# A change to a kernel

A Trainium2 kernel in raw Bass. Each change is traced through the code before it is run; then its result is given, and at the end why.

## The inputs

From the reference program:

~~~python
D_MODEL = 1024
BATCH = 1
SEQ = 256
DEPTH = 2
N_MIXERS = 2
RET_QK_DIM = 256
RET_HEADS = D_MODEL // RET_QK_DIM
RET_V_DIM = 2 * RET_QK_DIM
RET_QK = RET_HEADS * RET_QK_DIM
RET_V = RET_HEADS * RET_V_DIM
RET_CHUNK = 128
ROPE_BASE = 10000.0
DILATED_PAIRS = ((128, 1), (512, 4), (2048, 16))
ATT_GROUPS = 3
ATT_HEAD_DIM = 64
ATT_HEADS = D_MODEL // ATT_HEAD_DIM
ATT_GROUP_W = ATT_HEADS * ATT_HEAD_DIM
BAND_BLOCK = 128
NUM_BUCKETS = 32
MAX_DISTANCE = 2048
D_FF = ((8 * D_MODEL + 3 * 256 - 1) // (3 * 256)) * 256
DEEPNORM_ALPHA = (2 * DEPTH) ** 0.25
DEEPNORM_BETA = (8 * DEPTH) ** -0.25
LN_EPS = 1e-5
GN_EPS = 1e-5
GRID_W = 64
CTX_LEN = 256
N_EVEN = (DEPTH + 1) // 2
N_ODD = DEPTH // 2
C_HYENA = D_MODEL // 2
C_NA = D_MODEL - C_HYENA
NA_HEAD_DIM = 32
NA_HEADS = C_NA // NA_HEAD_DIM
NA_WIN_R = 8
NA_WIN_C = 16
NA_QB = 16
NA_BAND = NA_QB + NA_WIN_C
HYENA_ORDER = 2
HYENA_SHORT = 3
HYENA_EMB = 33
HYENA_BANDS = (HYENA_EMB - 1) // 2
HYENA_FILTER_HID = 64
def setup_inputs(seed=0):
    out = dict(first_inputs(seed))
    for name, value in second_inputs(seed + 1).items():
        if name != "x":
            out[name + "_2"] = value
    return out
def setup_inputs(seed=0):
    import zlib
    import numpy as np
    out = dict(_drawn_inputs(seed))
    spreads = {}
    factors = {'rel_bias': 2.976,
     'hy_f_b1_2': 2.698,
     'hy_f_b2_2': 2.713,
     'hy_f_freq_2': 8.0,
     'na_rpb_2': 2.863,
     'b_router_2': 2.837,
     'final_g_2': 8.535,
     'hy_short_b_2': 2.808}
    for name, (base, spread) in spreads.items():
        noise = np.random.default_rng([zlib.crc32(name.encode()), seed]).standard_normal(out[name].shape)
        drawn = base * np.exp(spread * noise) if base else spread * noise
        out[name] = __import__('jax').numpy.asarray(drawn.astype(out[name].dtype))
    for name, factor in factors.items():
        out[name] = (out[name] * factor).astype(out[name].dtype)
    return out
~~~

## The kernel

This version passes the check below. Parts that the changes do not touch are left out, as marked.

~~~python
from contextlib import ExitStack
import numpy as np
import concourse.bass as bass
from concourse import mybir
F32 = mybir.dt.float32
ALU = mybir.AluOpType
ACT = mybir.ActivationFunctionType
AX_X = mybir.AxisListType.X
P = 128
T = 256
TT = T // P
D = 1024
KD = D // P
# ... lines 14 to 20 left out
BANK = 512
NEG = -1.0e30
RH, RDK, RDV = 4, 256, 512
AG, AH, AHD = 3, 16, 64
# ... lines 25 to 28 left out
NH, NHD = 16, 32
# ... lines 30 to 32 left out
EXPERTS, FEXP = 8, 3584
# ... lines 34 to 75 left out
class Signal:
    def __init__(self, sem, stages, credits=0):
        self.sem = sem
        self.base = {}
        total = credits
        for name, count in stages:
            self.base[name] = total
            total += count
# ... lines 84 to 90 stand in the diff
TOKEN_BANK = (7, 7, 5, 7)
FORWARD_BANK = (5, 6, 5, 6)
BACK_BANK = (5, 6, 5, 5)
# ... lines 94 to 97 left out
def att_blocks(h):
    if h >= 12:
        return ()
    first = 9 * (h // 4 + 1) + (0, 3, 5, 7)[h % 4]
    return tuple(range(first, first + (3, 2, 2, 2)[h % 4]))
def build(nc, a, out):
    ctx = ExitStack()
    with ctx:
# ... lines 106 to 109 left out
        FR = mybir.dt.float32r
# ... lines 111 to 113 left out
        x_hi = sb("x_hi", [P, KD, T], FR)
        x_lo = sb("x_lo", [P, KD, T], FR)
        h_hi = sb("h_hi", [P, KD, T], FR)
        h_lo = sb("h_lo", [P, KD, T], FR)
        x_tok = sb("x_tok", [P, TT, D])
        work = sb("work", [P, TT, D])
# ... lines 120 to 128 left out
        mod = sb("mod", [P, 4, 24, 2])
        mod_a = sb("mod_a", [P, KD, 2])
        stat = sb("stat", [P, 64])
        router_w = sb("router_w", [P, KD, EXPERTS])
        router_b = sb("router_b", [P, EXPERTS])
        router_cols = sb("router_cols", [P, KD, 2 * EXPERTS], FR)
# ... lines 135 to 147 left out
        ps = ctx.enter_context(nc.psum_tensor("ps", [P, 8, BANK], F32))
        ident, rev, ones, tri, iota = (sq[:, i, :] for i in range(5))
# ... lines 150 to 159 left out
        def col(name, i, n=1):
            return cols[:, COL_AT[name] + i:COL_AT[name] + i + n]
# ... lines 162 to 171 left out
        def ada_acc(hl, j, ctx=0):
# ... lines 173 to 229 left out
        mod_tmp = hid[:, 0:2048].rearrange("p (k t) -> p k t", k=KD)
# ... lines 231 to 248 left out
        m_tok_hi = over_big("m_tok_hi", 4096, TT, D)
        m_tok_lo = over_big("m_tok_lo", 6144, TT, D)
# ... lines 251 to 253 left out
        gates_dram = nc.dram_tensor("gate_rows", [1, 4 * D], F32, kind="Internal").ap()
# ... lines 255 to 258 left out
        ada_step = sem("ada_step")
        ada_turned = sem("ada_turned")
        hi_ready = sem("hi_ready")
        split_ready = sem("split_ready")
        split_free = sem("split_free")
# ... lines 264 to 269 left out
        ln_in = sem("ln_in")
# ... lines 271 to 273 left out
        CUT = [("x0", 4), ("ret0", 4), ("ret1", 4), ("x1", 4), ("x2", 4), ("att", 4), ("x3", 4), ("m0", 4),
               ("mc", 4), ("hy", 4), ("nat", 2), ("m1", 4), ("m3", 4)]
        transposed = Signal(sem("transposed"), TR)
        fm_hi = Signal(sem("fm_hi"), CUT)
        fm_saved = Signal(sem("fm_saved"), CUT)
        x_kept = sem("x_kept")
        modulated = Signal(sem("modulated"), [("x1", 1), ("x3", 1), ("m0", 4), ("mc", 4), ("m1", 2), ("m2", 4), ("m3", 2)])
        act_modulated, mod_ready = sem("act_modulated"), sem("mod_ready")
# ... lines 282 to 287 left out
        x_summed = Signal(sem("x_summed"), [(n, 2) for n in ("mix", "ffn2", "fourier", "moe")])
        tile_summed = Signal(sem("tile_summed"), [(n, 1) for n in
                             ("ret_out", "ffn0", "att_out", "ffn1", "mix_out", "ffn2", "fourier")])
        acc_read = Signal(sem("acc_read"), [(n, 4) for n in
# ... lines 292 to 318 left out
        ada_saved = sem("ada_saved")
# ... lines 320 to 341 left out
        router_cut = sem("router_cut")
# ... lines 343 to 345 left out
        routed, route_exp = sem("routed"), sem("route_exp")
        route_var = sem("route_var")
        dve_step, act_step = sem("dve_step"), sem("act_step")
        def used(stage, n):
            return SPLIT + 2 * (FIRST_BLOCK[stage] + n) + 2
        block = ctx.enter_context(nc.Block())
        @block.sync
        def _(sp):
# ... lines 354 to 452 left out
            sp.dma_start(out[0:P, :], work[:, 0, :]).then_inc(out_done, 16)
            for half in range(2):
                c = slice(half * BANK, half * BANK + BANK)
                sp.wait_ge(x_ready.sem, x_ready.after("fin", 1 + half))
                sp.dma_start(out[P:2 * P, c], work[:, 1, c]).then_inc(out_done, 16)
            sp.wait_ge(out_done, 48)
        @block.gpsimd
        def _(pool):
# ... lines 461 to 470 left out
            def load_modulation(hl, first=0, end=12):
                for b in range(first, end):
                    n = 12 * hl + b
                    if n >= ADA_SLOTS:
                        pool.wait_ge(ada_used, n - ADA_SLOTS + 1)
                    c0 = (hl % 2) * 3 * D + b // 4 * D
                    k0 = 2 * (b % 4)
                    pool.dma_start(ada_raw[:, n % ADA_SLOTS, :, :], ada[:, hl // 2, k0:k0 + 2, c0:c0 + D]
                                   ).then_inc(ada_in[n % ADA_SLOTS], 16)
            def save_gate(hl):
# ... lines 481 to 487 stand in the diff
            def load_gate(hl, used_by):
                pool.wait_ge(*used_by)
                pool.dma_start(ln_gb[:, 0, :], gates_dram[0, hl * D:(hl + 1) * D].partition_broadcast(P)
                               ).then_inc(ln_in, 16)
                bias = a["b_ada_2"][hl // 2, (hl % 2) * 3072 + 2048:(hl % 2) * 3072 + 3072]
                pool.dma_start(ln_gb[:, 1, :], bias.partition_broadcast(P)).then_inc(ln_in, 16)
            def load_ln(n):
                if n == 2:
                    pool.wait_ge(x_ready.sem, x_ready.after("x2", 1))
                elif n:
                    pool.wait_ge(x_kept, 2 if n == 1 else 4)
                pool.dma_start(ln_gb[:, 0, :], a["ln_gain"][n // 2, n % 2, :].partition_broadcast(P)
                               ).then_inc(ln_in, 16)
                pool.dma_start(ln_gb[:, 1, :], a["ln_bias"][n // 2, n % 2, :].partition_broadcast(P)
                               ).then_inc(ln_in, 16)
# ... lines 503 to 520 left out
            pool.wait_ge(fm_saved.sem, fm_saved.after("att", 3))
# ... lines 522 to 534 left out
            pool.wait_ge(fm_saved.sem, fm_saved.after("mc", 3))
# ... lines 536 to 544 left out
            load_gate(0, (fm_saved.sem, fm_saved.after("nat", 1)))
            pool.dma_start(f_cs, a["fourier"][:, 0:4, :]).then_inc(aux["fourier_in"], 16)
            pool.dma_start(f_sin, a["fourier"][:, 4, :]).then_inc(aux["fourier_in"], 16)
            load_modulation(2, 0, ADA_SLOTS)
            load_gate(1, (x_summed.sem, x_summed.after("mix", 1)))
# ... lines 550 to 552 left out
            load_gate(2, (x_summed.sem, x_summed.after("ffn2", 1)))
            save_gate(3)
            load_gate(3, (x_summed.sem, x_summed.after("fourier", 1)))
            pool.dma_start(final_g, a["final_g_2"].partition_broadcast(P)).then_inc(aux["final_g"], 16)
        @block.tensor
        def _(pe):
            mm = nc.tensor.matmul
# ... lines 560 to 571 left out
            def x_all(k):
                return x_hi[:, k, :], x_lo[:, k, :]
# ... lines 574 to 588 left out
            def zero_products(n):
                for _ in range(n):
                    mm(ps[:, 7, :], m_zero[:, 0:P], m_zero, start=True, stop=True)
# ... lines 592 to 594 left out
            def tile_turned(stage, src, t):
                pe.wait_ge(x_ready.sem, x_ready.after(stage, t))
                for b in range(2):
                    for c in range(4):
                        last = nc.tensor.transpose(ps[:, 2 * t + b, c * P:(c + 1) * P],
                                                   src[:, t, (4 * b + c) * P:(4 * b + c + 1) * P], ident)
                    last.then_inc(transposed.sem, 1)
            def project_wide(stage, n, g, tiles, shift=0, after_quarter=None, banks=None, after_half=None, after_third=None):
# ... lines 603 to 608 left out
                for q in range(4):
                    hi, lo = (v.rearrange("p (k w) -> p k w", k=2) for v in half_block(stage, n + q // 2, q % 2))
                    for t, tile in enumerate(tiles):
                        for k in range(2):
                            kk = 2 * q + k
                            bank = 2 + (base + g + t + shift) % 6 if banks is None else banks[t]
# ... lines 615 to 645 left out
            def glu(stage, units, odd, tiles, lhs, at=HERE, per_item=0, after_first=None, in_second=None,
# ... lines 647 to 679 left out
                def turn(u, at, width=4):
# ... lines 681 to 754 left out
            def modulation(hl, stage, parts=range(24), unit=5, steps=None, bank=None):
                bank = 4 + hl % 2 if bank is None else bank
                pe.wait_ge(silu_done.sem, silu_done.after(stage, unit))
                pe.wait_ge(ada_step, steps or (40, 64, 88, 112)[hl])
                for f in parts:
                    c = slice(f % 8 * P, (f % 8 + 1) * P)
                    last = mm(ps[:, bank, 2 * f:2 * f + 1], ada_acc(hl, f // 8)[:, c], ones[:, 0:1],
                              start=True, stop=True)
                    if hl == 0 and f < 16:
                        last = mm(ps[:, bank, 2 * f + 1:2 * f + 2], ada_acc(hl, f // 8, 1)[:, c], ones[:, 0:1],
                                  start=True, stop=True)
                last.then_inc(ada_turned, 1)
# ... lines 767 to 790 left out
            def ret_values(h):
                pe.wait_ge(st_saved, h + 1)
                pe.wait_ge(proj_saved.sem, proj_saved.after("ret_in", 8 + 2 * h + 1))
                for t in range(TT):
# ... lines 795 to 797 left out
                    bank = 1 + u % 3
# ... lines 799 to 846 left out
            def att_block(n):
                part, bank = n % 9 // 3, 6 + n % 2
# ... lines 849 to 883 left out
            def att_mix(h, it):
# ... lines 885 to 889 left out
                both = psf[:, at:at + 2 * AHD].rearrange("p (a c) -> p a c", a=2)
# ... lines 891 to 1010 left out
            def modulated_input(stage):
                transposes(stage, work, KD, ready=stage)
# ... lines 1013 to 1124 left out
            def nat_mix(h, it):
# ... lines 1126 to 1129 left out
                both = psf[:, at:at + 2 * NHD].rearrange("p (a c) -> p a c", a=2)
# ... lines 1131 to 1166 left out
            pe.wait_ge(fm_saved.sem, fm_saved.after("hy", 3))
            wait_acc("mix_out")
            accumulate("mix_out", 0, x_tile, 0, True, False)
            pe.wait_ge(nat_scaled, TT)
            transposes("nat", work, 4, first_bank=6)
            accumulate("mix_out", 1, x_tile, 2, False, False)
            pe.wait_ge(fm_saved.sem, fm_saved.after("nat", 0))
            accumulate("mix_out", 2, x_tile, 4, False, False)
            pe.wait_ge(fm_saved.sem, fm_saved.after("nat", 1))
            accumulate_last("mix_out", 3, x_tile, 6)
            glu("ffn2", 5, True, TT, x_tile, src="m1", rows=work)
# ... lines 1178 to 1180 left out
            pe.wait_ge(ada_saved, 4)
            pe.wait_ge(gate_kept, 1)
            pe.wait_ge(aux["fourier_in"], 32)
            for g in range(4):
                pe.wait_ge(modulated.sem, modulated.after("m2", g))
# ... lines 1186 to 1193 left out
            for d in range(KD):
# ... lines 1195 to 1197 left out
                for part in range(2):
                    for t in range(TT):
# ... lines 1200 to 1202 left out
                        last = mm(ps[:, 4 + q, (d % 2) * T:(d % 2 + 1) * T], waves, turns,
# ... lines 1204 to 1206 left out
            wait_acc("fourier")
            for b in range(3):
                pe.wait_ge(proj_saved.sem, proj_saved.after("four_y", b))
# ... lines 1210 to 1229 stand in the diff
                        pe.wait_ge(m_tok_saved, q + 1)
                    for c in range(4):
                        k = 4 * (q % 2) + c
# ... lines 1233 to 1245 stand in the diff
            mm(ps[:, 4, 8:16], ones, m0, start=True, stop=False)
# ... lines 1247 to 1253 stand in the diff
                    for t in range(TT):
                        last = mm(psf[:, bank * BANK + k * P:bank * BANK + (k + 1) * P], src[:, t, k * P:(k + 1) * P], m_sel[:, t, :],
                                  start=t == 0, stop=t == TT - 1)
                last.then_inc(gathered, 1)
            def scatter(nth, stop=False):
                pe.wait_ge(yc_ready, nth + 1)
                for t in range(TT):
                    for half in range(2):
                        bank = (2, 3, 5, 7)[2 * t + half]
                        c = slice(half * 512, half * 512 + 512)
                        rows = m_selt[:, t * P:(t + 1) * P]
                        mm(ps[:, bank, :], rows, m_yc_hi[:, c], start=False, stop=False)
                        last = mm(ps[:, bank, :], rows, m_yc_lo[:, c], start=False, stop=stop)
# ... lines 1267 to 1306 left out
        def _(act):
            steps = [0]
            def link(ins):
                steps[0] += 1
                ins.then_inc(act_step, 1)
                act.wait_ge(act_step, steps[0])
            def ahead(stage, n, at=HERE, halves=(0, 1)):
                b = FIRST_BLOCK[stage] + n + AHEAD
                act.wait_ge(landed[SLOT_OF[b]],
                            at.plus(LANDING[b], 32 if b < FIRST_BLOCK["moe"] else 16, 112))
                for h in halves:
                    m = 2 * (b) + h
                    act.wait_ge(split_free, at.plus(m + 1, 12, 84))
                    nc.scalar.activation(w_hi[:, m % SPLIT, :], raw(SLOT_OF[b])[:, h * HALF:(h + 1) * HALF], ACT.Copy
                                         ).then_inc(hi_ready, 1)
            def save_fm(stage, n, first_bank=0, k0=0, hi=x_hi, rows=as_rows):
                for q in range(n):
                    act.wait_ge(transposed.sem, transposed.after(stage, q))
                    nc.scalar.activation(rows(hi[:, k0 + 2 * q:k0 + 2 * q + 2, :]),
                                         ps[:, first_bank + q % 4, :].rearrange("p (a i) -> p a i", i=P), ACT.Copy
                                         ).then_inc(fm_hi.sem, 1)
            def save_modulated(stage, hi=x_hi):
                for q in range(4):
                    act.wait_ge(modulated.sem, modulated.after(stage, q))
                    nc.scalar.activation(hi[:, 2 * q:2 * q + 2, :], mod_tmp[:, 2 * q:2 * q + 2, :], ACT.Copy
                                         ).then_inc(fm_hi.sem, 1)
            turns = [0]
            def tile_modulated(stage, t, b):
                q = 2 * t + b
                act.wait_ge(transposed.sem, transposed.after(stage, q))
                for i in range(4):
                    c = 4 * b + i
                    if stage in NORM_OF:
                        bias, scale = col("ln_b", 8 * NORM_OF[stage] + c), col("ln_g", 8 * NORM_OF[stage] + c)
                    else:
                        bias, scale = mod[:, int(stage[1]), c, 0:1], mod_a[:, c, 1:2]
                    ins = nc.scalar.activation(mod_tmp[:, c, t * P:(t + 1) * P], ps[:, q, i * P:(i + 1) * P],
                                               ACT.Identity, bias=bias, scale=scale)
                ins.then_inc(act_modulated, 1)
                turns[0] += 1
                return turns[0]
            def tile_modulated_high(stage, t, b, turn=None):
                if turn:
                    act.wait_ge(act_modulated, turn)
                else:
                    act.wait_ge(modulated.sem, modulated.after(stage, 0 if stage in NORM_OF else t))
                c = slice(4 * b, 4 * b + 4)
                nc.scalar.activation(x_hi[:, c, t * P:(t + 1) * P], mod_tmp[:, c, t * P:(t + 1) * P], ACT.Copy
                                     ).then_inc(fm_hi.sem, 1)
            def root(stage, tiles=range(TT)):
                for t in tiles:
                    act.wait_ge(moments.sem, moments.after(stage, t))
                    nc.scalar.activation(stat[:, 20 + t:21 + t], stat[:, 16 + t:17 + t], ACT.Sqrt
                                         ).then_inc(roots.sem, 1)
# ... lines 1361 to 1388 stand in the diff
                    ready(t)
                    square(src, t, work[:, t, :])
                root(stage)
            def glu(stage, units, odd, tiles, at=HERE, per_item=0, after_turn=None, in_second=None,
# ... lines 1393 to 1397 left out
                def high(u, at, width=4):
                    act.wait_ge(h_turned.sem, at.plus(h_turned.after(stage, u), 1, per_item))
                    src = psf[:, 6 * BANK:6 * BANK + width * tiles * P].rearrange("p (f t) -> p f t", f=width)
                    nc.scalar.activation(h_hi[:, 0:width, 0:tiles * P], src, ACT.Copy).then_inc(h_high.sem, 1)
                def silu(u, n, at, width=512):
                    act.wait_ge(split_free, at.plus(used(stage, n), 12, 84))
# ... lines 1404 to 1457 left out
            for nb in range(8):
# ... lines 1459 to 1465 left out
                for t in range(TT):
                    dst = (r_v if nb < 4 else r_gate)[:, t, (nb % 4) * BANK:(nb % 4 + 1) * BANK]
# ... lines 1468 to 1475 left out
            tile_modulated_high("x1", 0, 0, tile_modulated("x1", 0, 0))
            root("ln0", (1,))
            tile_modulated_high("x1", 0, 1, tile_modulated("x1", 0, 1))
            tile_modulated_high("x1", 1, 0)
            ahead("ret_out", 7)
            tile_modulated_high("x1", 1, 1, tile_modulated("x1", 1, 1))
# ... lines 1482 to 1486 left out
            def att_high(n):
# ... lines 1488 to 1494 left out
                if part == 0:
                    ins = nc.scalar.activation(turned(a_q_hi, quad, g), src.rearrange("p (a i) -> p a i", i=P), ACT.Copy,
                                               scale=AHD ** -0.5)
# ... lines 1498 to 1552 left out
            tile_modulated_high("x3", 0, 0, tile_modulated("x3", 0, 0))
            root("ln2", (1,))
            tile_modulated_high("x3", 0, 1, tile_modulated("x3", 0, 1))
            tile_modulated_high("x3", 1, 0)
            ahead("att_out", 3)
            tile_modulated_high("x3", 1, 1, tile_modulated("x3", 1, 1))
# ... lines 1559 to 1587 left out
            def x_of(stage, n):
                def ready(t):
                    act.wait_ge(x_summed.sem, x_summed.after(stage, t))
                return ready
# ... lines 1592 to 1626 left out
            def z_middle(i):
                ahead("w_in", 6 + i)
                act.wait_ge(split_free, used("w_in", 6 + i))
                for f in range(2):
                    c = 2 * i + f
                    ins = nc.scalar.activation(z[:, c, :], ps[:, Z_BANK[i], f * T:(f + 1) * T], ACT.Identity,
                                               bias=col("short_b", c), scale=col("short_w", 3 * c + 1))
# ... lines 1634 to 1662 left out
            act.wait_ge(split_free, used("w_in", 5))
            for t in range(4):
                nc.scalar.activation(n_v[:, 0, t, :], in_bank(6 + t), ACT.Copy).then_inc(in_hi, 1)
# ... lines 1666 to 1682 left out
            for t in range(TT):
                act.wait_ge(x_summed.sem, x_summed.after("mix", t))
                square(x_tok, t, work[:, t, :])
                root("m1", (t,))
            act.wait_ge(mod_ready, ACT_STAGE["m1"] + 1)
            tile_modulated_high("m1", 0, 0)
            tile_modulated_high("m1", 0, 1, tile_modulated("m1", 0, 1))
            tile_modulated_high("m1", 1, 0)
            ahead("mix_out", 3)
            tile_modulated_high("m1", 1, 1, tile_modulated("m1", 1, 1))
            glu("ffn2", 5, True, TT)
            rms("m2", x_tok, x_of("ffn2", 0))
            act.wait_ge(ada_turned, 5)
            nc.scalar.activation(mod[:, 2, 16:24, 0], ps[:, 5, 32:48].rearrange("p (f c) -> p f c", c=2)[:, :, 0], ACT.Copy
                                 ).then_inc(gate_kept, 1)
            ahead("ffn2", 32)
            for q in range(8):
                act.wait_ge(banked.sem, banked.after("four_a", q))
                src = ps[:, 4 + q % 4, 0:2 * HALF_WAVES].rearrange("p (a n) -> p a n", a=2)
                dst = f_a[:, q % 2, q // 2, :].rearrange("p (d a n) -> p d a n", d=2, a=2)
                nc.scalar.activation(dst[:, 0, :, :], src[:, :, 0:P], ACT.Copy)
                nc.scalar.activation(dst[:, 1, :, ::-1], src[:, :, 1:HALF_WAVES], ACT.Copy).then_inc(proj_saved.sem, 1)
            for q in range(4):
                act.wait_ge(banked.sem, banked.after("four_y", q))
                nc.scalar.activation(x_hi[:, 2 * q:2 * q + 2, :], ps[:, 4 + q, :], ACT.Copy
# ... lines 1708 to 1728 stand in the diff
                                     ).then_inc(m_g_saved, 1)
            def item_high(nth):
                act.wait_ge(m_g_saved, 2 * nth - 1)
                nc.scalar.activation(x_hi[:, :, 0:P], m_g[:, 0, :, :], ACT.Copy).then_inc(m_x_high, 1)
            act.wait_ge(gathered, 1)
            nc.scalar.activation(x_hi[:, :, 0:P], psf[:, 0:2 * BANK].rearrange("p (k s) -> p k s", k=KD), ACT.Copy
                                 ).then_inc(m_g_saved, 1)
            act.wait_ge(gathered, 2)
            act.wait_ge(m_g_saved, 1)
# ... lines 1738 to 1743 stand in the diff
                at = At(None, e)
                def next_high():
                    act.wait_ge(split_free, at.plus(used("moe", 37), 0, 84))
# ... lines 1747 to 1750 left out
                nc.scalar.activation(stat[:, 27:28], ones[:, 0:1], ACT.Silu)
                def weighted_high():
                    act.wait_ge(split_free, at.plus(used("moe", 41), 0, 84))
                    act.wait_ge(scattered, e + 1)
                    act.wait_ge(sel_kept, e + 2)
                    nc.scalar.activation(m_yc_hi[:, :], ps[:, 0:2, :].rearrange("p b n -> p (b n)"), ACT.Copy,
                                         scale=m_gate).then_inc(yc_high, 1)
# ... lines 1758 to 1760 left out
            for t in range(TT):
                act.wait_ge(x_summed.sem, x_summed.after("moe", t))
                square(x_tok, t, work[:, t, :])
                act.wait_ge(moments.sem, moments.after("fin", t))
                nc.scalar.activation(stat[:, 20 + t:21 + t], stat[:, 16 + t:17 + t], ACT.Sqrt).then_inc(roots.sem, 1)
        @block.vector
        def _(dve):
            V = nc.vector
            steps = [0]
            def link(ins):
                steps[0] += 1
                ins.then_inc(dve_step, 1)
                dve.wait_ge(dve_step, steps[0])
            V.memset(stat[:, 5:6], 0.0).then_inc(split_free, SPLIT)
# ... lines 1775 to 1777 left out
            V.memset(stat[:, 4:5], 0.0).then_inc(acc_read.sem, 4)
            def ahead(stage, n, at=HERE, halves=(0, 1)):
                b = FIRST_BLOCK[stage] + n + AHEAD
                for h in halves:
                    m = 2 * (b) + h
                    dve.wait_ge(hi_ready, at.plus(m + 1, 12, 84))
                    V.tensor_tensor(w_lo[:, m % SPLIT, :], raw(SLOT_OF[b])[:, h * HALF:(h + 1) * HALF],
                                    w_hi[:, m % SPLIT, :].bitcast(F32), ALU.subtract).then_inc(split_ready, 1)
            def save_fm(stage, n, first_bank=0, k0=0, rows=as_rows, hi=x_hi, lo=x_lo):
                for q in range(n):
                    dve.wait_ge(fm_hi.sem, fm_hi.after(stage, q))
                    V.tensor_tensor(rows(lo[:, k0 + 2 * q:k0 + 2 * q + 2, :]),
                                    ps[:, first_bank + q % 4, :].rearrange("p (a i) -> p a i", i=P),
                                    rows(hi[:, k0 + 2 * q:k0 + 2 * q + 2, :]).bitcast(F32), ALU.subtract
                                    ).then_inc(fm_saved.sem, 1)
            def tile_low(stage, t, b):
                q = 2 * t + b
                dve.wait_ge(fm_hi.sem, fm_hi.after(stage, q))
                c, i = slice(4 * b, 4 * b + 4), slice(t * P, (t + 1) * P)
                V.tensor_tensor(x_lo[:, c, i], mod_tmp[:, c, i], x_hi[:, c, i].bitcast(F32), ALU.subtract
                                ).then_inc(fm_saved.sem, 1)
# ... lines 1799 to 1815 left out
            def layer_norm(stage, xs, n, acc, alpha=ALPHA, by_tile=False, beside=None):
# ... lines 1817 to 1821 left out
                def moment(t):
                    dve.wait_ge(acc_read.sem, acc_read.after(stage, 2 * t + 1))
# ... lines 1824 to 1835 left out
                dve.wait_ge(tile_summed.sem, tile_summed.after(stage))
                add(0)
                moment(0)
                if by_tile:
# ... lines 1840 to 1845 left out
                    dve.wait_ge(split_free, acc)
# ... lines 1847 to 1858 left out
                dve.wait_ge(split_free, acc)
                add(1)
                moment(1)
                dve.wait_ge(ln_in, 32 * (n + 1))
                normalise(0)
                normalise(1)
                dve.wait_ge(x_ready.sem, x_ready.after(xs, 1))
            def rms_moments(stage, tiles=range(TT)):
                for t in tiles:
                    dve.wait_ge(squares.sem, squares.after(stage, t))
                    V.tensor_scalar(stat[:, 16 + t:17 + t], stat[:, 24 + t:25 + t], 1.0 / D, RMS_EPS, ALU.mult,
                                    ALU.add).then_inc(moments.sem, 1)
            def rms_scale(stage, src, dst, tiles=range(TT)):
                for t in tiles:
                    dve.wait_ge(roots.sem, roots.after(stage, t))
                    link(V.reciprocal(stat[:, 22 + t:23 + t], stat[:, 20 + t:21 + t]))
                    ins = V.tensor_scalar(dst[:, t, :], src[:, t, :], stat[:, 22 + t:23 + t], None, ALU.mult)
                    if stage == "fin":
                        link(ins)
                        ins = V.tensor_tensor(dst[:, t, :], dst[:, t, :], ln_gb[:, 0, :], ALU.mult)
                    ins.then_inc(x_ready.sem, 1)
            def modulate(stage, src, hl, which, hi, lo):
# ... lines 1881 to 1894 stand in the diff
                                              mod_a[:, c, 1:2], mod[:, hl, c, which:which + 1], ALU.mult, ALU.add)
                    ins.then_inc(modulated.sem, 1)
# ... lines 1897 to 1906 stand in the diff
                    dve.wait_ge(fm_saved.sem, fm_saved.after(stage, 3))
            def residual(stage, xs, acc, hl):
                dve.wait_ge(ln_in, 32 * (5 + hl))
                link(V.tensor_tensor(ln_gb[:, 0, :], ln_gb[:, 0, :], ln_gb[:, 1, :], ALU.add))
                for t in range(TT):
                    if t == 0:
                        dve.wait_ge(tile_summed.sem, tile_summed.after(stage))
                    else:
                        dve.wait_ge(split_free, acc)
                    for half in range(2):
                        c = slice(half * 512, half * 512 + 512)
                        V.tensor_tensor(work[:, t, c], ps[:, 2 * t + half, :], ln_gb[:, 0, c], ALU.mult
                                        ).then_inc(acc_read.sem, 1)
                    dve.wait_ge(acc_read.sem, acc_read.after(stage, 2 * t + 1))
# ... lines 1921 to 1968 stand in the diff
                n = 12 * hl + b
                dve.wait_ge(ada_in[n % ADA_SLOTS], 16 * (n // ADA_SLOTS + 1))
                if done[0]:
                    dve.wait_ge(ada_step, done[0])
                acc, c = ada_acc(hl, b // 4, ctx), silu_c[:, kk, ctx:ctx + 1]
# ... lines 1974 to 1980 left out
                if i % 2 and (ctx or hl or b >= 8):
# ... lines 1982 to 2017 left out
            def filter_sizes():
                both = y_abs[:, :, :, :].rearrange("p t (o s) c -> p t o s c", o=2)
# ... lines 2020 to 2045 left out
            def glu(stage, units, odd, tiles, at=HERE, per_item=0, in_first=None, after_first=None,
# ... lines 2047 to 2056 left out
                def hidden(u, n, at, width=512):
                    dve.wait_ge(split_free, at.plus(used(stage, n), 12, 84))
# ... lines 2059 to 2098 left out
                    ahead(stage, n + 1, at, (0,))
                    in_last()
                    ahead(stage, n + 1, at, (1,))
# ... lines 2102 to 2108 stand in the diff
                    c = slice(first, min(end, 16))
                    ins = V.tensor_tensor(mod[:, hl, c, 0:n], src[:, c, 0:n],
                                          b_ada[:, hl, c].unsqueeze(2).broadcast_to([P, c.stop - first, n]), ALU.add)
                if end == 24:
                    ins = V.tensor_copy(mod[:, hl, 16:24, 0:1], src[:, 16:24, 0:1])
                ins.then_inc(ada_saved, 1)
                dve.wait_ge(ada_saved, part)
# ... lines 2116 to 2363 left out
            def conv_low(half):
                for c in (2 * half, 2 * half + 1):
                    dve.wait_ge(fm_hi.sem, fm_hi.after("hy", c))
                    dve.wait_ge(conv_out, 4 + c + 1)
                    V.tensor_tensor(x_lo[:, c, :], z[:, c, :], x_hi[:, c, :].bitcast(F32), ALU.subtract
                                    ).then_inc(fm_saved.sem, 1)
# ... lines 2370 to 2400 left out
            for h in range(NH):
# ... lines 2402 to 2409 left out
                elif h in FORWARD_HEAD:
                    conv_spectrum(FORWARD_HEAD.index(h))
                elif h in BACK_HEAD:
# ... lines 2413 to 2420 left out
            for t in range(TT):
                w = work[:, t, 0:HC].rearrange("p (h c) -> p h c", h=NH)
                V.tensor_tensor(w, w, a_stat[:, 4 + t, :].unsqueeze(2).broadcast_to([P, NH, NHD]), ALU.mult
                                ).then_inc(nat_scaled, 1)
# ... lines 2425 to 2431 stand in the diff
            modulate("m2", x_tok, 2, 0, None, None)
            ahead("ffn2", 32)
            for q in range(4):
                dve.wait_ge(four_hi, q + 1)
                c = slice(2 * q, 2 * q + 2)
                V.tensor_tensor(x_lo[:, c, :], ps[:, 4 + q, :]
                                .rearrange("p (k t) -> p k t", k=2), x_hi[:, c, :].bitcast(F32), ALU.subtract
                                ).then_inc(proj_saved.sem, 1)
            ahead("fourier", 0)
# ... lines 2441 to 2450 left out
            ahead("fourier", 1)
            for half in range(2):
                c = slice(half * BANK, half * BANK + BANK)
# ... lines 2454 to 2466 stand in the diff
            logit, mask = route[:, :, 0, :], route[:, :, 1, :]
            link(V.tensor_tensor(logit, ps[:, 5, 0:2 * EXPERTS].rearrange("p (t e) -> p t e", t=TT),
                                 router_b[:, :].unsqueeze(1).broadcast_to([P, TT, EXPERTS]), ALU.add))
# ... lines 2470 to 2486 left out
            link(ins)
            first, second = stat[:, 52:54], stat[:, 54:56]
            for c in range(2):
# ... lines 2490 to 2496 stand in the diff
            link(V.tensor_scalar(item_pos[:, :, 0:EXPERTS], r_later, -1.0, None, ALU.add))
            pos_rows = item_pos[:, :, :].rearrange("p t e -> p (t e)")
            for t in range(TT):
# ... lines 2500 to 2537 left out
            link(V.reduce_sum(item_gate[:, :, EXPERTS:ITEMS - 1], r_slots, AX_X))
            dve.wait_ge(gathered, 2)
            V.tensor_copy(x_lo[:, 0:4, 0:P], ps[:, 6, :].rearrange("p (k s) -> p k s", k=4)).then_inc(m_x_cut, 1)
# ... lines 2541 to 2546 stand in the diff
            gate_flat = item_gate[:, :, :].rearrange("p t e -> p (t e)")
            def select(at_item):
# ... lines 2549 to 2557 left out
            def item_low(nth):
                dve.wait_ge(m_g_saved, 2 * nth)
                V.tensor_copy(x_lo[:, :, 0:P], m_g[:, 1, :, :]).then_inc(m_x_cut, 1)
            with dve.Fori(0, count) as e:
# ... lines 2562 to 2568 left out
                def finish():
                    dve.wait_ge(split_free, at.plus(used("moe", 37), 0, 84))
# ... lines 2571 to 2582 left out
            dve.wait_ge(ln_in, 32 * 8)
# ... lines 2584 to 2590 left out
            def summed_rows(t):
                V.tensor_tensor(x_tok[:, t, :], x_tok[:, t, :], work[:, t, :], ALU.add).then_inc(x_summed.sem, 1)
# ... lines 2593 to 2700 left out
    ins = {n: nc.dram_tensor(f"in_{n}", v.shape, _mybir.dt.float32, kind="ExternalInput").ap()
           for n, v in arrays.items()}
# ... lines 2703 to 2706 left out
~~~

## The check

Each version is built for the chip and then run in the instruction-level simulator with its race detector on. The run must end, and the outputs must be finite and agree with the reference within bounds. A version can fail by a data race, a semaphore race, a deadlock, NaN or inf, wrong values, a read of memory that it has not written, or a refusal by the build. The simulator fills memory that was never written with NaN and refuses most reads of bytes that still belong to an earlier tile. The race detector takes semaphore waits and drains, with what follows from them, as order. Queue order serves between TensorE's matmuls and transposes, except in the row-tile case below; on another engine it does not order a compute instruction's write after an earlier compute instruction's read, whatever the distance. It also counts as data races, when nothing orders them, two engines on one PSUM bank and 32-partition quadrant, reads included; two matmuls from different row tiles of one tiling mode into one bank and quadrant; and two Pool instructions in which different Q7 cores both read or both write the same 16 partitions, the cores being counted from each operand's start partition. A wait on an engine's compute instruction covers its earlier compute instructions. Most reads of SBUF or PSUM bytes last written under another tensor's name are refused, padding included.

## Change 1, to the kernel above

~~~diff
--- before.py
+++ after.py
@@ -84,7 +84,6 @@
     def after(self, stage, k=0):
         return self.base[stage] + k + 1
 ACT_STAGE = {"m1": 0, "m3": 1}
-ACT_TURNS = {"x1": 0, "x3": 3, "m1": 6, "m3": 8}
 NORM_OF = {"x1": 0, "x3": 2}
 QUAD_BANK = (6, 7, 6, 5)
 Z_BANK = (5, 6, 7, 5, 7, 7)
@@ -481,7 +480,7 @@
                 if hl == 2:
                     pool.wait_ge(gate_kept, 1)
                 else:
-                    pool.wait_ge(ada_saved, (2, 3, None, 5)[hl])
+                    pool.wait_ge(ada_saved, (2, 3, None, 6)[hl])
                 pool.dma_start(gates_dram[0, hl * D:(hl + 1) * D].rearrange("(k p) -> p k", p=P),
                                mod[:, hl, 16:24, 0], allow_slow_non_contiguous=True).then_inc(aux["gates_out"], 16)
                 pool.wait_ge(aux["gates_out"], 16 * (hl + 1))
@@ -1210,20 +1209,13 @@
                 accumulate("fourier", b, x_tile, 2 * b, b == 0, False)
             pe.wait_ge(proj_saved.sem, proj_saved.after("four_y", 3))
             accumulate_last("fourier", 3, x_tile, 6)
-            modulation(3, "ffn2")
+            modulation(3, "ffn2", range(16))
             pe.wait_ge(yc_ready, 1)
-            zero_products(5)
-            modulated_input("m3")
-            zero_products(3)
-            pe.wait_ge(router_cut, 2)
-            pe.wait_ge(ada_saved, 5)
-            for k in range(KD):
-                if k % 2 == 0:
-                    pe.wait_ge(fm_saved.sem, fm_saved.after("m3", k // 2))
-                for part in range(2):
-                    last = mm(ps[0:2 * EXPERTS, 4, 0:T], router_cols[:, k, :], x_all(k)[part],
-                              start=part == 0 and k == 0, stop=part == 1 and k == KD - 1)
-            last.then_inc(routed, 1)
+            zero_products(1)
+            tile_turned("m3", work, 0)
+            modulation(3, "ffn2", range(16, 24), bank=6)
+            tile_turned("m3", work, 1)
+            zero_products(6)
             def token_rows(part, src, first=0, end=4):
                 for q in range(first, end):
                     if part:
@@ -1233,13 +1225,25 @@
                         last = nc.tensor.transpose(ps[:, q, c * P:(c + 1) * P],
                                                    src[:, k, q // 2 * P:(q // 2 + 1) * P].bitcast(F32), ident)
                     last.then_inc(m_tok_turned, 1)
-            token_rows(0, x_hi, 0, 1)
+            pe.wait_ge(fm_saved.sem, fm_saved.after("m3", 1))
+            token_rows(0, x_hi, 0, 2)
+            pe.wait_ge(router_cut, 2)
+            pe.wait_ge(ada_saved, 6)
+            for k in range(KD):
+                if k % 4 == 0:
+                    pe.wait_ge(fm_saved.sem, fm_saved.after("m3", 2 + k // 4))
+                for part in range(2):
+                    last = mm(ps[0:2 * EXPERTS, 4, 0:T], router_cols[:, k, :], x_all(k)[part],
+                              start=part == 0 and k == 0, stop=part == 1 and k == KD - 1)
+            last.then_inc(routed, 1)
+            token_rows(0, x_hi, 2, 3)
             pe.wait_ge(logits_kept, 1)
             for t in range(TT):
                 last = mm(ps[:, 5, t * EXPERTS:(t + 1) * EXPERTS], logits_t[:, t * P:(t + 1) * P],
                           both_parts[0:2 * EXPERTS, :], start=True, stop=True)
             last.then_inc(routed, 1)
-            token_rows(0, x_hi, 1, 4)
+            token_rows(0, x_hi, 3, 4)
+            token_rows(1, x_lo, 0, 2)
             pe.wait_ge(ranked, 1)
             m0, m1 = route[:, 0, 1, :], route[:, 1, 1, :]
             mm(ps[:, 4, 0:8], tri, m0, start=True, stop=True)
@@ -1247,7 +1251,7 @@
             mm(ps[:, 4, 8:16], tri, m1, start=False, stop=True)
             mm(ps[:, 4, 16:24], ones, m0, start=True, stop=False)
             mm(ps[:, 4, 16:24], ones, m1, start=False, stop=True).then_inc(routed, 1)
-            token_rows(1, x_lo)
+            token_rows(1, x_lo, 2, 4)
             def gather(part, nth, bank=0):
                 src = (m_tok_hi, m_tok_lo)[part]
                 for k in range(KD):
@@ -1361,28 +1365,6 @@
             def square(src, t, junk):
                 nc.scalar.activation(junk, src[:, t, :], ACT.Square, accum_out=stat[:, 24 + t:25 + t]
                                      ).then_inc(squares.sem, 1)
-            def modulated_parts(stage):
-                hl = int(stage[1])
-                def odd(q):
-                    act.wait_ge(transposed.sem, transposed.after(stage, q))
-                    for c in (2 * q, 2 * q + 1):
-                        ins = nc.scalar.activation(mod_tmp[:, c, :], ps[:, q, (c % 2) * T:(c % 2 + 1) * T], ACT.Identity,
-                                                   bias=mod[:, hl, c, 0:1], scale=mod_a[:, c, 1:2])
-                    ins.then_inc(act_modulated, 1)
-                def high(q):
-                    if q % 2:
-                        act.wait_ge(act_modulated, ACT_TURNS[stage] + q // 2 + 1)
-                    else:
-                        act.wait_ge(modulated.sem, modulated.after(stage, q // 2))
-                    nc.scalar.activation(x_hi[:, 2 * q:2 * q + 2, :], mod_tmp[:, 2 * q:2 * q + 2, :], ACT.Copy
-                                         ).then_inc(fm_hi.sem, 1)
-                act.wait_ge(mod_ready, ACT_STAGE[stage] + 1)
-                odd(1)
-                high(0)
-                high(1)
-                odd(3)
-                high(2)
-                high(3)
             def rms(stage, src, ready):
                 nc.scalar.activation(stat[:, 26:27], ones[:, 0:1], ACT.Sqrt)
                 for t in range(TT):
@@ -1708,21 +1690,32 @@
                                      ).then_inc(four_hi, 1)
             act.wait_ge(aux["router"], 32)
             nc.scalar.activation(router_cols[:, :, 0:EXPERTS], router_w[:, :, :], ACT.Copy).then_inc(router_cut, 1)
-            for b in range(3):
+            for b in range(2):
                 ahead("fourier", b)
-            rms("m3", x_tok, x_of("fourier", 0))
-            ahead("fourier", 3)
-            modulated_parts("m3")
-            def token_rows(part, dst):
-                for q in range(4):
+            nc.scalar.activation(stat[:, 26:27], ones[:, 0:1], ACT.Sqrt)
+            for t in range(TT):
+                act.wait_ge(x_summed.sem, x_summed.after("fourier", t))
+                square(x_tok, t, work[:, t, :])
+                root("m3", (t,))
+            act.wait_ge(mod_ready, ACT_STAGE["m3"] + 1)
+            turn = tile_modulated("m3", 0, 1)
+            tile_modulated_high("m3", 0, 0)
+            tile_modulated_high("m3", 0, 1, turn)
+            turn = tile_modulated("m3", 1, 1)
+            tile_modulated_high("m3", 1, 0)
+            tile_modulated_high("m3", 1, 1, turn)
+            def token_rows(part, dst, first=0, end=4):
+                for q in range(first, end):
                     act.wait_ge(m_tok_turned, 4 * part + q + 1)
                     nc.scalar.activation(dst[:, q // 2, q % 2 * BANK:(q % 2 + 1) * BANK], ps[:, q, :], ACT.Copy
                                          ).then_inc(m_tok_saved, 1)
+            token_rows(0, m_tok_hi, 0, 2)
             nc.scalar.activation(stat[:, 28:29], ones[:, 0:1], ACT.Exp)
-            token_rows(0, m_tok_hi)
+            token_rows(0, m_tok_hi, 2, 4)
+            token_rows(1, m_tok_lo, 0, 2)
             act.wait_ge(route_var, 1)
             nc.scalar.activation(stat[:, 50:52], stat[:, 48:50], ACT.Exp).then_inc(route_exp, 1)
-            token_rows(1, m_tok_lo)
+            token_rows(1, m_tok_lo, 2, 4)
             def keep(part, nth):
                 act.wait_ge(gathered, 2 * nth - 1 + part)
                 nc.scalar.activation(m_g[:, part, :, :].rearrange("p k s -> p (k s)"), psf[:, 0:2 * BANK], ACT.Copy
@@ -1738,6 +1731,8 @@
             nc.scalar.activation(x_lo[:, 4:8, 0:P], ps[:, 7, :].rearrange("p (k s) -> p k s", k=4), ACT.Copy
                                  ).then_inc(m_x_high, 1)
             nc.scalar.activation(stat[:, 28:29], ones[:, 0:1], ACT.Silu)
+            for b in range(2, 4):
+                ahead("fourier", b)
             act.wait_ge(table_ready, 1)
             count = act.value_load(table[0:1, ITEMS - 1:ITEMS], min_val=EXPERTS, max_val=ITEMS - 1)
             with act.Fori(0, count) as e:
@@ -1881,14 +1876,11 @@
                 g = col("norm_g", hl * 8, 8)
                 link(V.tensor_scalar(mod_a[:, :, 0], mod[:, hl, 8:16, which], 1.0, None, ALU.add))
                 link(V.tensor_tensor(mod_a[:, :, 1], mod_a[:, :, 0], g, ALU.mult))
-                both = stage in ACT_STAGE
-                if both:
-                    V.memset(stat[:, 29:30], 0.0).then_inc(mod_ready, 1)
                 if stage != "mc":
                     rms_moments(stage)
                     rms_scale(stage, src, work)
                 dst = f_x if hi is None else mod_tmp
-                for q in range(0, 4, 2 if both else 1):
+                for q in range(4):
                     dve.wait_ge(transposed.sem, transposed.after(stage, q))
                     for c in (2 * q, 2 * q + 1):
                         ins = V.tensor_scalar(dst[:, c, :], ps[:, q, (c % 2) * T:(c % 2 + 1) * T],
@@ -1897,10 +1889,7 @@
                 if hi is not None:
                     for q in range(4):
                         dve.wait_ge(fm_hi.sem, fm_hi.after(stage, q))
-                        if not both:
-                            dve.wait_ge(modulated.sem, modulated.after(stage, q))
-                        elif q % 2 == 0:
-                            dve.wait_ge(modulated.sem, modulated.after(stage, q // 2))
+                        dve.wait_ge(modulated.sem, modulated.after(stage, q))
                         c = slice(2 * q, 2 * q + 2)
                         V.tensor_tensor(lo[:, c, :], mod_tmp[:, c, :], hi[:, c, :].bitcast(F32), ALU.subtract
                                         ).then_inc(fm_saved.sem, 1)
@@ -1921,48 +1910,51 @@
                     V.tensor_tensor(x_tok[:, t, :], x_tok[:, t, :], work[:, t, :], ALU.add
                                     ).then_inc(x_summed.sem, 1)
                 dve.wait_ge(x_summed.sem, x_summed.after(xs, 1))
-            def mixer_residual():
-                g = col("norm_g", 8, 8)
-                dve.wait_ge(ln_in, 32 * 5)
+            def gate_rows(hl):
+                dve.wait_ge(ln_in, 32 * (5 + hl - 1))
                 link(V.tensor_tensor(ln_gb[:, 0, :], ln_gb[:, 0, :], ln_gb[:, 1, :], ALU.add))
-                link(V.tensor_scalar(mod_a[:, :, 0], mod[:, 1, 8:16, 0], 1.0, None, ALU.add))
-                link(V.tensor_tensor(mod_a[:, :, 1], mod_a[:, :, 0], g, ALU.mult))
+            def modulation_factors(hl):
+                link(V.tensor_scalar(mod_a[:, :, 0], mod[:, hl, 8:16, 0], 1.0, None, ALU.add))
+                link(V.tensor_tensor(mod_a[:, :, 1], mod_a[:, :, 0], col("norm_g", 8 * hl, 8), ALU.mult))
                 V.memset(stat[:, 29:30], 0.0).then_inc(mod_ready, 1)
+            def residual_by_tile(acc_stage, xs, stage, last, factors, between):
+                hl = int(stage[1])
                 def weighted(t):
                     for half in range(2):
                         c = slice(half * 512, half * 512 + 512)
                         V.tensor_tensor(work[:, t, c], ps[:, 2 * t + half, :], ln_gb[:, 0, c], ALU.mult
                                         ).then_inc(acc_read.sem, 1)
-                    dve.wait_ge(acc_read.sem, acc_read.after("mix_out", 2 * t + 1))
+                    dve.wait_ge(acc_read.sem, acc_read.after(acc_stage, 2 * t + 1))
                 def summed(t):
                     V.tensor_tensor(x_tok[:, t, :], x_tok[:, t, :], work[:, t, :], ALU.add
                                     ).then_inc(x_summed.sem, 1)
-                    dve.wait_ge(x_summed.sem, x_summed.after("mix", t))
+                    dve.wait_ge(x_summed.sem, x_summed.after(xs, t))
                 def modulate_first(t):
-                    dve.wait_ge(transposed.sem, transposed.after("m1", 2 * t))
+                    dve.wait_ge(transposed.sem, transposed.after(stage, 2 * t))
                     for c in range(4):
                         ins = V.tensor_scalar(mod_tmp[:, c, t * P:(t + 1) * P], ps[:, 2 * t, c * P:(c + 1) * P],
-                                              mod_a[:, c, 1:2], mod[:, 1, c, 0:1], ALU.mult, ALU.add)
+                                              mod_a[:, c, 1:2], mod[:, hl, c, 0:1], ALU.mult, ALU.add)
                     ins.then_inc(modulated.sem, 1)
-                    dve.wait_ge(modulated.sem, modulated.after("m1", t))
-                dve.wait_ge(tile_summed.sem, tile_summed.after("mix_out"))
+                    dve.wait_ge(modulated.sem, modulated.after(stage, t))
+                dve.wait_ge(tile_summed.sem, tile_summed.after(acc_stage))
                 weighted(0)
                 summed(0)
-                dve.wait_ge(split_free, used("mix_out", 3))
+                dve.wait_ge(split_free, last)
                 weighted(1)
-                rms_moments("m1", (0,))
+                rms_moments(stage, (0,))
                 summed(1)
-                rms_scale("m1", x_tok, work, (0,))
-                rms_moments("m1", (1,))
+                rms_scale(stage, x_tok, work, (0,))
+                rms_moments(stage, (1,))
+                factors()
                 modulate_first(0)
-                rms_scale("m1", x_tok, work, (1,))
-                tile_low("m1", 0, 0)
+                rms_scale(stage, x_tok, work, (1,))
+                tile_low(stage, 0, 0)
                 modulate_first(1)
-                tile_low("m1", 0, 1)
-                tile_low("m1", 1, 0)
-                ahead("mix_out", 3)
-                tile_low("m1", 1, 1)
-                dve.wait_ge(fm_saved.sem, fm_saved.after("m1", 3))
+                tile_low(stage, 0, 1)
+                tile_low(stage, 1, 0)
+                between()
+                tile_low(stage, 1, 1)
+                dve.wait_ge(fm_saved.sem, fm_saved.after(stage, 3))
             done = [0]
             def ada_add(hl, i, ctx=0):
                 b, kk = i // 2, 2 * (i // 2 % 4) + i % 2
@@ -2102,7 +2094,7 @@
             dve.wait_ge(consts_in, 32)
             b_ada = cols[:, COL_AT["b_ada"]:COL_AT["b_ada"] + 96].rearrange("p (l f) -> p l f", l=4)
             def save_modulation(hl, part, first=0, end=24, bank=None):
-                dve.wait_ge(ada_turned, 6 if part == 5 else part)
+                dve.wait_ge(ada_turned, part + 1 if part >= 5 else part)
                 n = 1 if hl else 2
                 src = ps[:, 4 + hl % 2 if bank is None else bank, 0:48].rearrange("p (f c) -> p f c", c=2)
                 if first < 16:
@@ -2425,7 +2417,9 @@
             save_fm("nat", 2, first_bank=6, k0=4, rows=reversed_rows)
             for b in range(3):
                 ahead("mix_out", b)
-            mixer_residual()
+            gate_rows(1)
+            modulation_factors(1)
+            residual_by_tile("mix_out", "mix", "m1", used("mix_out", 3), lambda: None, lambda: ahead("mix_out", 3))
             glu("ffn2", 5, True, TT, beside=ada_ffn2)
             residual("ffn2", "ffn2", used("ffn2", 32), 1)
             save_modulation(2, 4, 0, 16)
@@ -2454,13 +2448,15 @@
                 V.tensor_copy(m_yc_hi[:, c], m_none)
                 V.tensor_copy(m_yc_lo[:, c], m_none)
             V.tensor_copy(m_selt[:, :], m_none[:, 0:T]).then_inc(sel_kept, 1)
-            ahead("fourier", 2)
             dve.wait_ge(router_cut, 1)
             V.tensor_tensor(router_cols[:, :, EXPERTS:], router_w[:, :, :],
                             router_cols[:, :, 0:EXPERTS].bitcast(F32), ALU.subtract).then_inc(router_cut, 1)
-            residual("fourier", "fourier", used("fourier", 3), 2)
-            save_modulation(3, 5)
-            modulate("m3", x_tok, 3, 0, x_hi, x_lo)
+            gate_rows(3)
+            def factors_m3():
+                save_modulation(3, 5, 0, 16)
+                modulation_factors(3)
+            residual_by_tile("fourier", "fourier", "m3", used("fourier", 3), factors_m3, lambda: None)
+            save_modulation(3, 6, 16, 24, bank=6)
             dve.wait_ge(routed, 1)
             V.tensor_copy(logits_t, ps[0:2 * EXPERTS, 4, 0:T]).then_inc(logits_kept, 1)
             dve.wait_ge(routed, 2)
@@ -2490,7 +2486,6 @@
                 ins = V.reduce_sum((first, second)[c], r_masked[:, :, c, :], AX_X)
             link(ins)
             V.tensor_tensor(stat[:, 48:50], second, first, ALU.subtract).then_inc(route_var, 1)
-            ahead("fourier", 3)
             dve.wait_ge(routed, 3)
             link(V.scalar_tensor_tensor(r_later, ps[:, 4, 0:2 * EXPERTS].rearrange("p (t e) -> p t e", t=TT), 1.0, mask,
                                         ALU.add, ALU.mult))
@@ -2541,6 +2536,8 @@
             dve.wait_ge(m_x_cut, 1)
             dve.wait_ge(m_g_saved, 1)
             V.memset(stat[:, 3:4], 0.0).then_inc(m_g_saved, 1)
+            for b in range(2, 4):
+                ahead("fourier", b)
             dve.wait_ge(table_ready, 1)
             count = dve.value_load(table[0:1, ITEMS - 1:ITEMS], min_val=EXPERTS, max_val=ITEMS - 1)
             pos_flat = item_pos[:, :, :].rearrange("p t e -> p (t e)")
~~~

### Trace

1. Hunks in diff order:
- `ACT_TURNS` is deleted.
- `save_gate(3)` waits `ada_saved` 6 instead of 5.
- PE: `modulation(3)` is split into `range(16)` (default bank 5) and `range(16, 24)` in bank 6. `modulated_input("m3")` becomes two `tile_turned` calls (banks 0/1, then 2/3). Router matmuls (bank 4) and `token_rows` (banks 0-3) are reordered.
- ACT: `modulated_parts` is deleted. m3 goes through `tile_modulated` and `tile_modulated_high`. `ahead("fourier", 2..3)` moves to just before the loop. `token_rows` is split.
- DVE: `modulate` loses `both`. `mixer_residual` is generalised into `residual_by_tile`. `save_modulation` is split into parts 5 and 6, and `ahead("fourier", 2)` and `3` move late.

2. Deleted names. `ACT_TURNS` was read only in `modulated_parts`, also deleted. `turns[0]` now numbers the m3 turns: x1 makes 3, x3 makes 3, m1 makes 2, so m3 gets 9 and 10. The former waits were `8 + q // 2 + 1`, also 9 and 10. The printed counts agree.

3. Signal totals for m3. `modulated` is declared `("m3", 2)`, and `modulate_first` runs twice. `fm_hi` and `fm_saved` are declared 4, with four `tile_modulated_high` and four `tile_low`. `tile_turned` posts 2 per tile, 4 in all, as the four quarters did. `acc_read` gets 4, `x_summed` 2. `mod_ready` gets one memset from `modulation_factors(1)` and one from `modulation_factors(3)`; ACT waits 1 and 2. All bases downstream stay put.

4. Gate rows. `gate_rows(hl)` waits `32 * (5 + hl - 1)`. For hl=1 that is 160, the old `32 * 5`. For hl=3 it is 224, the old `32 * (5 + 2)`: four `load_ln` pairs plus `load_gate(0..2)`. `load_gate(3)` overwrites `ln_gb` only after `x_summed.after("fourier", 1)`, later than both `weighted` calls.

5. `ada_turned` and `ada_saved`. Part 5 waits `part + 1` = 6, which `modulation(3, "ffn2", range(16))` posts. Part 6 waits 7, posted by the second call. For first=16 the bias branch `if first < 16` is skipped and `end == 24` copies `mod[:, 3, 16:24]`, so `ada_saved` reaches 5 then 6. `save_gate(3)` at 6 sees the gate.

6. Could those parts deadlock PE and DVE? PE posts 6 before any m3 transpose. It then waits `x_ready` m3 tile 0, posted by `rms_scale(stage, x_tok, work, (0,))` before `factors()`. DVE then needs `transposed` 0, which PE posts in `tile_turned("m3", work, 0)`. PE posts 7 without a new DVE need, and waits tile 1's `x_ready`, from `rms_scale(..., (1,))` after `modulate_first(0)`. No cycle.

7. ACT against DVE in the same stretch. DVE: weighted 0, summed 0, weighted 1, `rms_moments (0,)` (needs `squares` 0), summed 1, `rms_scale (0,)` (needs `roots` 0). ACT: wait `x_summed` 0, square 0, root 0 (needs `moments` 0), then tile 1. Each need is met by an earlier entry. Then ACT runs turn 9 (`transposed` 1 and `mod_ready` 2), high(0,0) (`modulated` 0), high(0,1). DVE's `tile_low(stage, 0, 0)` needs only `fm_hi` 0. Tile 1 repeats this pattern and advances.

8. Banks: does splitting by tile put two engines on one bank? For tile 0 DVE reads bank 0 and ACT reads bank 1 (`ps[:, q, ...]`, q=1). PE meanwhile writes bank 6, then 2 and 3. DVE's part 5 read is bank 5, and PE's second part goes to 6, so they stay apart. Banks 2 and 3 were read by `weighted(1)`, which precedes `x_ready` m3 0. Bank 6 was last used by four_y q=2, behind PE's `proj_saved.after("four_y", 3)` and the earlier waits in that loop. `zero_products` uses bank 7 only.

9. `token_rows(0, x_hi, 0, 2)` overwrites banks 0 and 1 after `fm_saved.after("m3", 1)`. That is `tile_low(0,1)`, later than `modulate_first(0)` on DVE and dependent on `fm_hi` 1, which follows ACT's read of bank 1. The data, tile 0 of all eight k, are written by then. q=2 and q=3 come after the router loop's waits for 2 and 3, so banks 2 and 3 have been read.

10. Router loop. k=0..3 wait `fm_saved` 2, which is `tile_low(1,0)`: both tiles of x_lo for k 0-3. k=4..7 wait 3. Bank 5 is overwritten after `ada_saved` 6, past DVE's reads of banks 5 and 6; later users of bank 6 stand behind the same wait.

11. Token-row interleave. PE emits part 0 q0,q1; q2; q3; part 1 q0,q1; then waits `ranked`. ACT saves q0,q1; q2,q3; part 1 q0,q1; then waits `route_var`. Part 1 q waits `m_tok_saved` q+1, given by earlier ACT saves. ACT needs `m_tok_turned` 6 before `route_exp`, and PE posts 6 before `ranked`. Order agrees on both sides.

12. Write-after-read on buffers. `x_hi` is rewritten by ACT only after `transposed` m3, and PE's fourier matmuls precede those transposes, in program-order completion as the Trainium skill's TensorE page states for MATMULs. `work` is overwritten by `square` only after `x_summed`, and by `rms_scale` after `roots`. `mod_a` is rewritten after the `link` wait in `gate_rows(3)`, covering m2's reads. ACT reads it after `mod_ready`, which follows the links. `stat` 16/20/22/24 are chained through `squares`, `moments` and `roots`.

13. Moved `ahead("fourier", 2..3)`. Question: does PE need those splits before DVE and ACT pass `used("fourier", 3)`? They prepare blocks 2+AHEAD and 3+AHEAD. With AHEAD at least 2 they belong to moe. With AHEAD 1, `ahead("fourier", 2)` would supply fourier block 3 and all would hang. AHEAD is in left-out lines. The increment of 12 halves per unit requires SPLIT to divide 12. `ahead(n)` followed by a wait for `used(n)` in `z_middle` suggests SPLIT = 2·AHEAD, so AHEAD 1 would mean a single-block buffer, which looks improbable for a scheme cutting halves ahead. This remains open, leaning safe.

14. With AHEAD at least 2, the late calls stand in the same order on ACT and DVE, before `table_ready` and the loop. The routing and gathers printed use no weight block, so nothing waits for them earlier. How SP's loads interleave is left out.

15. Weighing: counts, banks and buffer orders close. The riskiest new access is PE's early transposes into banks 0 and 1, closed by `pe.wait_ge(fm_saved.sem, fm_saved.after("m3", 1))`. The residual risk is a hang through the postponed splits. The forecast is a pass.

Verdict before the run: it passes the check (chance of passing: 81 in 100).

### Result

The version passed the check. It also gave the right result on a Trainium2 chip.

## Why change 1 passed

A near version failed with a data race:

~~~text
PsumBankConflict: PSUM bank conflict (core 0): PE WRITE(ps) and the earlier DVE READ(ps) both use PSUM bank 5, partitions 0-31, and nothing orders them: the earlier instruction is DVE instruction #1339 and engine PE is only synchronized with DVE instructions through #1337.
Prior Instruction I-15995 : DVE TensorTensor wait:S[ada_turned]>=6 out=[dt.float32@mod_set+144:[[192, 128], [2, 16]]] in=[dt.float32@ps_set+2560:[[4096, 128], [2, 16]], dt.float32@cols_set+88:[[268, 128], [1, 16]]] op=AluOpType.add  update:S[ada_saved]++1
[cut]
~~~

From that version to this one:

~~~diff
--- before.py
+++ after.py
@@ -1214,5 +1214,5 @@
             zero_products(1)
             tile_turned("m3", work, 0)
-            modulation(3, "ffn2", range(16, 24))
+            modulation(3, "ffn2", range(16, 24), bank=6)
             tile_turned("m3", work, 1)
             zero_products(6)
@@ -2457,5 +2457,5 @@
                 modulation_factors(3)
             residual_by_tile("fourier", "fourier", "m3", used("fourier", 3), factors_m3, lambda: None)
-            save_modulation(3, 6, 16, 24)
+            save_modulation(3, 6, 16, 24, bank=6)
             dve.wait_ge(routed, 1)
             V.tensor_copy(logits_t, ps[0:2 * EXPERTS, 4, 0:T]).then_inc(logits_kept, 1)
~~~

The easiest place to break is the second part of `modulation(3, ...)`. PE reaches it after `tile_turned("m3", work, 0)`, whose only wait on DVE is `x_ready` for tile 0. DVE posts that in `rms_scale(stage, x_tok, work, (0,))`, before `factors()` calls `save_modulation(3, 5, 0, 16)`, so PE may be writing while DVE still reads bank 5 (4 + 3 % 2).

The near version left out `bank=6`. Its message shows DVE #1339 reading `ps_set+2560`, which is 5 × 512, in even columns 0 to 30, while PE is ordered only through #1337. The part of the message shown gives the PE write no id, but the only PE write that the repair moves is the matmuls for f = 16 to 23, in even columns 32 to 46, so the write is theirs. Disjoint columns do not help: by the check's rule and the Trainium skill's PSUM page, two engines on one bank and quadrant conflict.

With `bank=6` on both the PE and DVE calls, the overlap falls on different banks. Bank 6 is free of its four_y contents behind `pe.wait_ge(proj_saved.sem, proj_saved.after("four_y", 3))`. Bank 5 is written again only after `pe.wait_ge(ada_saved, 6)`. In the kernel before the change one `modulation(3, "ffn2")` wrote all 24 parts before the single save, and the next printed write to bank 5 followed `pe.wait_ge(ada_saved, 5)`.

The trace in hindsight. The forecast was right. Step 8 decided it: "DVE's part 5 read is bank 5, and PE's second part goes to 6", with step 10 closing later writes to bank 5. Step 15 named the transposes into banks 0 and 1 as the riskiest access, but the near run shows the tighter spot was bank 5. Step 13 rested on the unprinted `AHEAD` and `SPLIT`, and step 14 on the unprinted SP loads. The pass settles that the postponed splits do not hang in the checked run. The chip's right result is separate evidence for its own run.

To carry over. When one PSUM result is split into two matmul groups with separate readers, and the first reader may start before the second group is written, check whether TensorE is ordered after that reader before writing the second group; if not, the second group needs such an order or another bank or quadrant, since disjoint columns of one bank and quadrant still conflict.
